# A change to a kernel

A Trainium2 kernel in Tile. Each change is traced through the code before it is run; then its result is given, and at the end why.

## The inputs

From the reference program:

~~~python
D_MODEL = 2048
BATCH = 1
SEQ = 256
DEPTH = 2
N_MIXERS = 4
ROPE_THETA = 500000.0
ROT_FRACTION = 4
NORM_EPS = 1e-6
NEG_INF = -1e30
Q_BLOCK = 128
MOBA_HEADS = D_MODEL // 128
MOBA_HEAD_DIM = 128
MOBA_BLOCK = 256
MOBA_TOPK = 3
MOBA_Q_CHUNK = 32
MLA_HEADS = D_MODEL // 128
MLA_Q_RANK = D_MODEL // 4
MLA_KV_RANK = D_MODEL // 4
MLA_NOPE_DIM = 128
MLA_ROPE_DIM = 64
MLA_V_DIM = 128
SWA_HEADS = D_MODEL // 64
SWA_KV_HEADS = SWA_HEADS // 8
SWA_HEAD_DIM = 64
SWA_WINDOW = 128
DIFF_HEADS = D_MODEL // 256
DIFF_HEAD_DIM = 128
D_FF = ((8 * D_MODEL // 3 + 255) // 256) * 256
CONV_WIDTH = 3
kernel_name = 'hybrid_moba_mla_swa_diff_convffn'
F32 = jnp.float32
~~~

The reference program's inputs, by name, type and shape:

~~~text
x: float32 [1, 256, 2048]
attn_norm: float32 [2, 2048]
ffn_norm: float32 [2, 2048]
moba_wq: float32 [1, 2048, 2048]
moba_wk: float32 [1, 2048, 2048]
moba_wv: float32 [1, 2048, 2048]
moba_gq: float32 [1, 128]
moba_gk: float32 [1, 128]
moba_wo: float32 [1, 2048, 2048]
mla_wq_a: float32 [1, 2048, 512]
mla_g_qa: float32 [1, 512]
mla_wq_b: float32 [1, 512, 3072]
mla_wkv_a: float32 [1, 2048, 576]
mla_g_kva: float32 [1, 512]
mla_wkv_b: float32 [1, 512, 4096]
mla_g_qn: float32 [1, 128]
mla_g_kn: float32 [1, 128]
mla_g_qr: float32 [1, 64]
mla_g_kr: float32 [1, 64]
mla_wo: float32 [1, 2048, 2048]
swa_wq: float32 [0, 2048, 2048]
swa_wk: float32 [0, 2048, 256]
swa_wv: float32 [0, 2048, 256]
swa_gq: float32 [0, 64]
swa_gk: float32 [0, 64]
swa_sinks: float32 [0, 32]
swa_wo: float32 [0, 2048, 2048]
diff_wq: float32 [0, 2048, 2048]
diff_wk: float32 [0, 2048, 2048]
diff_wv: float32 [0, 2048, 2048]
diff_gq: float32 [0, 128]
diff_gk: float32 [0, 128]
diff_lq1: float32 [0, 128]
diff_lk1: float32 [0, 128]
diff_lq2: float32 [0, 128]
diff_lk2: float32 [0, 128]
diff_g_sub: float32 [0, 256]
diff_wo: float32 [0, 2048, 2048]
ffn_w_gate: float32 [2, 2048, 5632]
ffn_w_up: float32 [2, 2048, 5632]
ffn_conv_w: float32 [2, 3, 5632]
ffn_conv_b: float32 [2, 5632]
ffn_w_down: float32 [2, 5632, 2048]
~~~

## The kernel

This version passes the check below. Parts that the changes do not touch are left out, as marked.

~~~python
import math
from contextlib import ExitStack
import numpy as np
import concourse.bass as bass
import concourse.tile as tile
from concourse import mybir
# ... lines 7 to 12 stand in the diff
P = 128
S = 256
D = 2048
NT = S // P
KD = D // P
H = 16
DFF = 5632
NF = DFF // P
EPS = 1e-6
NEG = -1e30
# ... lines 23 to 34 stand in the diff
class Stream:
    def __init__(self, nc, raw_pool, part_pool, units):
        self.nc, self.raw_pool, self.part_pool = nc, raw_pool, part_pool
        self.units = units
        self.pieces = [(u, i, n) for u, (_, k, n) in enumerate(units) for i in range(k)]
        self.raw, self.parts = {}, {}
        self.loaded = self.split_to = 0
    def load(self, upto):
        while self.loaded < min(upto, len(self.units)):
            u = self.loaded
            src, k, n = self.units[u]
            t = self.raw_pool.tile([P, 4 * 512], F32, name="raw")
            self.nc.sync.dma_start(t[:, : k * n], src)
# ... lines 48 to 65 stand in the diff
            u, j, n = self.pieces[i]
            self.load(u + AHEAD_UNITS)
            w = self.raw[u][:, j * n : (j + 1) * n]
            hi = self.part_pool.tile([P, 512], F32R, name="whi")
            lo = self.part_pool.tile([P, 512], F32R, name="wlo")
            self.nc.scalar.copy(hi[:, :n], w)
            self.nc.vector.tensor_tensor(
                lo[:, :n], w, hi[:, :n].bitcast(F32), op=ALU.subtract
            )
            self.parts[i] = (hi, lo, n)
            self.split_to += 1
# ... lines 77 to 79 left out
def trunk(ctx: ExitStack, tc: tile.TileContext, a, out):
    nc = tc.nc
    const = ctx.enter_context(tc.tile_pool(name="const", bufs=1))
    keep = ctx.enter_context(tc.tile_pool(name="keep", bufs=1))
    raw_pool = ctx.enter_context(tc.tile_pool(name="raw", bufs=AHEAD_UNITS))
    part_pool = ctx.enter_context(tc.tile_pool(name="parts", bufs=AHEAD_PIECES + 1))
    small = ctx.enter_context(tc.tile_pool(name="small", bufs=4))
    ps_acc = ctx.enter_context(tc.tile_pool(name="ps_acc", bufs=4, space=PSUM))
    ps_tp = ctx.enter_context(tc.tile_pool(name="ps_tp", bufs=2, space=PSUM))
    ps_sc = ctx.enter_context(tc.tile_pool(name="ps_sc", bufs=2, space=PSUM))
    ctx.enter_context(tc.manual_schedule())
    mm = nc.tensor.matmul
    def units_of(name, n=512):
        w = a[name]
        return [(w[u], w.shape[2] // n, n) for u in range(w.shape[0])]
    def grouped(name, per, g):
        return units_of(name)[g * per : (g + 1) * per]
    units = []
    for g in range(4):
        for name in ("moba_wq", "moba_wk", "moba_wv"):
            units += grouped(name, 4, g)
# ... lines 101 to 111 stand in the diff
    units += units_of("ffn_down1")
    ws = Stream(nc, raw_pool, part_pool, units)
    att = ExitStack()
    att_pool = att.enter_context(tc.tile_pool(name="att", bufs=2))
    xT = keep.tile([P, KD, S], F32, name="xT")
# ... lines 117 to 140 stand in the diff
        out=ident, in_=ident, compare_op=ALU.not_equal, fill=1.0, base=0,
        pattern=[[-1, P]], channel_multiplier=1,
    )
    mhalf = const.tile([P, 64], F32, name="mhalf")
    nc.gpsimd.memset(mhalf, -0.5)
    mask = const.tile([P, 3 * P], F32, name="mask")
    nc.gpsimd.memset(mask, 0.0)
    for c in (0, 2):
# ... lines 149 to 152 left out
    quanta = []
    side, ahead = {}, {}
    def at(q, f, *args):
        side.setdefault(q, []).append((f, args))
    def first(q, f, *args):
        ahead.setdefault(q, []).append((f, args))
    def add(f, *args):
        quanta.append((f, args))
        return len(quanta) - 1
    def tok_major(state, lhs, kt, k_last, t_hi, t_lo, n):
        if kt == 0:
            state["acc"] = [ps_acc.tile([P, 512], F32, name="acc") for _ in range(NT)]
        src = lhs()
        for t in range(NT):
            hi = src[:, kt, t * P : (t + 1) * P]
            lo = src[:, kt, S + t * P : S + (t + 1) * P]
# ... lines 169 to 171 left out
            mm(o, lo, t_hi[:, :n], start=False, stop=kt == k_last)
    def feat_major(state, rhs, k0, k_last, t_hi, t_lo, n):
        if k0 == 0:
            state["acc"] = ps_acc.tile([P, 512], F32, name="acc")
        src, o = rhs(), state["acc"]
        for k in range(n // P):
            kt = k0 + k
            w_hi, w_lo = t_hi[:, k * P : (k + 1) * P], t_lo[:, k * P : (k + 1) * P]
            if kt < k_last:
                mm(o, w_hi, src[:, kt, :], start=kt == 0, stop=False)
                mm(o[:, :S], w_lo, src[:, kt, :S], start=False, stop=False)
# ... lines 183 to 188 stand in the diff
        for k in range(n // P):
            kt = k0 + k
            w_hi, w_lo = t_hi[:, k * P : (k + 1) * P], t_lo[:, k * P : (k + 1) * P]
            mm(o, w_hi, src[:, kt, :S], start=first and k == 0, stop=False, skip_group_check=True)
            mm(o, w_hi, src[:, kt, S:], start=False, stop=False, skip_group_check=True)
            mm(o, w_lo, src[:, kt, :S], start=False, stop=kt == k_last, skip_group_check=True)
    def halves(dst, acc, base=None):
        t = small.tile([P, S], F32, name="half", bufs=2)
        nc.scalar.copy(t, acc[:, S:])
        if base is not None:
            nc.vector.tensor_tensor(t, t, base, op=ALU.add)
        dst = t if dst is None else dst
        nc.vector.tensor_tensor(dst, acc[:, :S], t, op=ALU.add)
        return dst
# ... lines 203 to 228 stand in the diff
            self.rstd_b = spread_rows(self.rstd) if self.spread else None
    def column_rstd(acc, inv_n):
        st = ps_tp.tile([P, 512], F32, name="tp")
        for t in range(NT):
            mm(st[:, t : t + 1], acc[:, t * P : (t + 1) * P], ones, start=True, stop=True)
        ms = small.tile([P, NT], F32, name="ms")
        nc.vector.tensor_scalar(ms, st[:, :NT], inv_n, EPS, op0=ALU.mult, op1=ALU.add)
        r = small.tile([P, NT], F32, name="rstd")
        nc.gpsimd.tensor_tensor(r, ms, mhalf[:, :NT], op=ALU.pow)
        return r
    def spread_rows(r):
        pb = ps_tp.tile([P, 512], F32, name="tp")
        for t in range(NT):
            nc.tensor.transpose(
                pb[:, t * P : (t + 1) * P], r[:, t : t + 1].to_broadcast([P, P]), ident
            )
# ... lines 245 to 268 stand in the diff
                src = self.state["acc"][t][:, : n * dh]
                if self.scale is None:
                    nc.scalar.copy(dst, src)
                else:
                    nc.scalar.activation(dst, src, AF.Copy, scale=self.scale()[:, t : t + 1])
        def squares(self, t):
            for i in range(self.n):
                junk = att_pool.tile([P, P], F32, name="junk", bufs=2)
                nc.vector.tensor_tensor_reduce(
                    out=junk[:, : self.dh], in0=self.x[:, t, i], in1=self.x[:, t, i], scale=1.0,
                    scalar=0.0, op0=ALU.mult, op1=ALU.add, accum_out=self.ss[:, t, i : i + 1],
                )
        def rstd(self):
            n = self.n
            ms = small.tile([P, NT * n], F32, name="hms")
            nc.vector.tensor_scalar(
                ms, self.ss.rearrange("p t n -> p (t n)"), 1.0 / self.dh, EPS,
                op0=ALU.mult, op1=ALU.add,
            )
# ... lines 288 to 293 stand in the diff
                nc.vector.scalar_tensor_tensor(
# ... lines 295 to 319 stand in the diff
            for i in range(2):
                for t in range(NT):
                    c = (i0 + i) * P
                    nc.tensor.transpose(
# ... lines 324 to 335 stand in the diff
            self.oT, self.scale, self.rope = oT, scale, rope
        def scores(self):
            sc = ps_sc.tile([P, 512], F32, name="sc")
            qT, kT, i = self.qT(), self.kT(), self.i
            for q0, n, c in ((0, P, 0), (P, S, P)):
                o = sc[:, c : c + n]
                mm(o, qT[:, i, q0 : q0 + P], kT[:, i, :n], start=True, stop=self.rope is None)
                if self.rope is not None:
                    qr, kr = self.rope()
                    mm(o, qr[:, q0 : q0 + P], kr[:, :n], start=False, stop=True)
            self.sc = sc
        def biased(self):
            self.s = att_pool.tile([P, 3 * P], F32, name="s", bufs=3)
            self.st = small.tile([P, 8], F32, name="sst")
            for c, n, k in ((0, P, 0), (P, S, 1)):
                nc.vector.tensor_tensor_reduce(
                    out=self.s[:, c : c + n], in0=self.sc[:, c : c + n], in1=mask[:, c : c + n],
                    scale=1.0, scalar=-3e38, op0=ALU.add, op1=ALU.max,
# ... lines 354 to 370 left out
        def turn(self):
            tp = ps_tp.tile([P, 512], F32, name="tp")
# ... lines 373 to 375 left out
        def turned(self):
            self.pT = att_pool.tile([P, 3 * P], F32, name="pT", bufs=2)
            nc.scalar.copy(self.pT, self.tp[:, : 3 * P])
        def values(self):
            o = ps_sc.tile([P, 512], F32, name="sc")
            v = self.v()
            vs = slice(self.i * P, (self.i + 1) * P)
            mm(o[:, :S], v[:, 0, vs], self.pT[:, :S], start=True, stop=False)
            mm(o[:, P:S], v[:, 1, vs], self.pT[:, S:], start=False, stop=True)
            self.o = o
        def parted(self):
            oT = self.oT()
            hi, lo = oT[:, self.h, :S], oT[:, self.h, S:]
            nc.scalar.copy(hi, self.o[:, :S])
            nc.vector.tensor_tensor(lo, self.o[:, :S], hi.bitcast(F32), op=ALU.subtract)
        def plan(self, q, q_values):
            at(q, self.scores)
# ... lines 393 to 400 stand in the diff
    env = {}
    def moba_tiles(g):
        if g == 0:
            env["oT"] = att_pool.tile([P, H, 2 * S], F32R, name="oT", bufs=1)
        env["qT", g] = att_pool.tile([P, 4, S], F32, name="qT")
        env["kT", g] = att_pool.tile([P, 4, S], F32, name="kT")
        env["v", g] = att_pool.tile([P, NT, 512], F32, name="v")
    def evac_values(state, key, scale):
        for t in range(NT):
            dst, src = env[key][:, t, :], state["acc"][t][:, :512]
            if scale is None:
                nc.scalar.copy(dst, src)
            else:
                nc.scalar.activation(dst, src, AF.Copy, scale=scale()[:, t : t + 1])
    def plan_heads(q, hs, key, step):
        at(q, hs.evac)
        for t in range(NT):
            at(q + step * (1 + t), hs.squares, t)
        at(q + step * 3, hs.rstd)
        for t in range(NT):
            at(q + step * (5 + t), hs.scaled, t)
            at(q + step * (5 + t), hs.rotate, t)
        for i0 in (0, 2):
# ... lines 424 to 431 stand in the diff
            for kt in range(KD):
                q = add(tok_major, state, lambda: n1.h, kt, KD - 1)
                if g == 0 and kind == "q" and kt + 1 < KD:
                    first(q + 1, n1.scaled, kt + 1)
# ... lines 436 to 451 stand in the diff
                4 * g + i, lambda g=g: env["qT", g], lambda g=g: env["kT", g], lambda g=g: env["v", g],
# ... lines 453 to 465 stand in the diff
            states.setdefault(pr, {})
            fresh = pr not in seen
# ... lines 468 to 480 stand in the diff
    n2 = Norm(C_FN, True)
    plan_wo(n2, WO_ORDER)
    ffn = {}
    def open_ffn(layer):
        if layer == 0:
            att.close()
        else:
            att2.close()
        ffn["stack"] = ExitStack()
        ffn["pool"] = ffn["stack"].enter_context(tc.tile_pool(name=f"ffn{layer}", bufs=2))
        ffn["a"] = ffn["pool"].tile([P, NF, 2 * S], F32R, name="a", bufs=1)
        ffn["g"] = [ffn["pool"].tile([P, S + 2], F32, name=f"g{i}", bufs=1) for i in range(2)]
        for g in ffn["g"]:
            nc.vector.memset(g[:, 0:2], 0.0)
    class FTile:
        def __init__(self, layer, j, norm):
            self.layer, self.j, self.norm = layer, j, norm
            self.gate, self.up = {}, {}
# ... lines 499 to 518 left out
        def scaled(self):
            nc.vector.tensor_tensor(self.c, self.c, self.norm.rstd_b, op=ALU.mult)
# ... lines 521 to 523 left out
        def high(self):
            nc.scalar.copy(ffn["a"][:, self.j, :S], self.c)
        def low(self):
            a_ = ffn["a"]
            nc.vector.tensor_tensor(
                a_[:, self.j, S:], self.c, a_[:, self.j, :S].bitcast(F32), op=ALU.subtract
            )
    def plan_gate_up(layer, norm):
        for j in range(NF):
            f = FTile(layer, j, norm)
            for kind, st in (("g", f.gate), ("u", f.up)):
# ... lines 535 to 537 left out
                if kind == "g":
# ... lines 539 to 544 left out
                    at(q + 4, f.scaled)
                else:
                    at(q, f.product)
                    at(q + 1, f.high)
                    at(q + 2, f.low)
    plan_gate_up(0, n2)
    n3 = Norm(C_AN + KD, False)
# ... lines 552 to 563 stand in the diff
    q_start = len(quanta)
    def open_mla():
        nonlocal att_pool
        ffn["stack"].close()
        att_pool = att2.enter_context(tc.tile_pool(name="att2", bufs=2))
# ... lines 569 to 576 stand in the diff
                env["ckv"][:, t, half * KVN : (half + 1) * KVN], state["acc"][t][:, :KVN],
                AF.Copy, scale=n3.rstd[:, t : t + 1],
            )
    def kva_stats():
# ... lines 581 to 587 stand in the diff
                    accum_out=ss[:, t, k : k + 1],
                )
        ms = small.tile([P, NT * 2], F32, name="kvms")
        nc.vector.tensor_scalar(ms, ss.rearrange("p t k -> p (t k)"), EPS, None, op0=ALU.add)
        env["kvr"] = small.tile([P, NT * 2], F32, name="kvr")
        nc.gpsimd.tensor_tensor(env["kvr"], ms, mhalf[:, : NT * 2], op=ALU.pow)
    def kva_scale():
        r = env["kvr"]
        for t in range(NT):
            c = env["ckv"][:, t]
            nc.vector.tensor_scalar(c[:, :512], c[:, :512], r[:, 2 * t : 2 * t + 1], None, op0=ALU.mult)
# ... lines 599 to 602 left out
    def kva_rotate():
        env["krr"] = att_pool.tile([P, NT, 2, 64], F32, name="krr", bufs=1)
        for t in range(NT):
            x = env["ckv"][:, t, 512:]
            ct = tab[:, T_LC + t * 64 : T_LC + (t + 1) * 64]
            st = tab[:, T_LS + t * 64 : T_LS + (t + 1) * 64]
            t1 = att_pool.tile([P, 64], F32, name="kro1", bufs=2)
            t2 = att_pool.tile([P, 64], F32, name="kro2", bufs=2)
# ... lines 611 to 615 left out
    def kva_turn(r):
        tp = ps_tp.tile([P, 512], F32, name="tp")
# ... lines 618 to 622 left out
        hi, lo = env["ckvT"][:, r, :S], env["ckvT"][:, r, S:]
        nc.scalar.activation(hi, tp[:, :S], AF.Copy, scale=g)
        nc.vector.scalar_tensor_tensor(
            lo, tp[:, :S], g, hi.bitcast(F32), op0=ALU.mult, op1=ALU.subtract
        )
    def kr_turn():
        tp = ps_tp.tile([P, 512], F32, name="tp")
        for t in range(NT):
            nc.tensor.transpose(
                tp[:, t * P : (t + 1) * P], env["krr"][:, t].rearrange("p i d -> p (i d)"), ident
            )
# ... lines 634 to 652 stand in the diff
        src = halves(None, state["acc"])
        hi, lo = env["cqT"][:, r, :S], env["cqT"][:, r, S:]
        nc.scalar.activation(hi, src, AF.Copy, scale=g)
        nc.vector.scalar_tensor_tensor(lo, src, g, hi.bitcast(F32), op0=ALU.mult, op1=ALU.subtract)
        if r == 0:
# ... lines 658 to 664 stand in the diff
        st = ps_tp.tile([P, 512], F32, name="tp")
        for t in range(NT):
            mm(st[:, t : t + 1], cq["acc"][:, t * P : (t + 1) * P], ones, start=True, stop=True)
        ms = small.tile([P, NT], F32, name="cms")
        r = n3.rstd
        nc.vector.tensor_scalar(ms, st[:, :NT], 1.0 / 512, None, op0=ALU.mult)
        nc.vector.tensor_tensor(ms, ms, r, op=ALU.mult)
        nc.vector.tensor_tensor(ms, ms, r, op=ALU.mult)
        nc.vector.tensor_scalar(ms, ms, EPS, None, op0=ALU.add)
        f = small.tile([P, NT], F32, name="cf")
        nc.gpsimd.tensor_tensor(f, ms, mhalf[:, :NT], op=ALU.pow)
        cq["scale"] = small.tile([P, NT], F32, name="cscale", bufs=1)
        nc.vector.tensor_tensor(cq["scale"], f, r, op=ALU.mult)
    for r in range(4):
        state = {}
# ... lines 680 to 726 stand in the diff
                4 * g + i, lambda g=g: env["qT", g], lambda g=g: env["kT", g], lambda g=g: env["v", g],
                i, lambda: env["oT"], MLA_SCALE,
# ... lines 729 to 735 stand in the diff
    plan_down_feat(None)
    assert len(quanta) == len(ws.pieces), (len(quanta), len(ws.pieces))
    for f, args in side.pop(-1):
        f(*args)
# ... lines 740 to 746 stand in the diff
    for q in sorted(side):
        for g, gargs in side[q]:
            g(*gargs)
    ffn["stack"].close()
def wo_order(opened):
    order = []
    for lo, hi in ((0, opened), *((j, j + 2) for j in range(opened, KD, 2))):
        if hi - lo > 2:
            for kqs in ((0, 1), (2,), (3,)):
                order += [(j, kq) for j in range(lo, hi) for kq in kqs]
# ... lines 757 to 776 left out
def _columns(v):
    return v.reshape(-1, P).T
def _rotary(rot):
    half = rot // 2
# ... lines 781 to 786 left out
def _layout(i):
# ... lines 788 to 796 left out
    for layer in range(2):
        o[f"ffn_down{layer}"] = _by_feature(f["ffn_w_down"][layer])
    o["mla_wkv_a"] = _by_token(f["mla_wkv_a"][0], KVN)
    o["mla_wq_a"] = _by_feature(f["mla_wq_a"][0])
    wqb = f["mla_wq_b"][0].reshape(512, H, 192)
    o["mla_wqn"] = _by_token(np.ascontiguousarray(wqb[:, :, :128]).reshape(512, -1))
    o["mla_wqr"] = _by_token(np.ascontiguousarray(wqb[:, :, 128:]).reshape(512, -1))
# ... lines 804 to 814 stand in the diff
    o["tab"] = np.ascontiguousarray(np.concatenate([mc, ms, lc, ls], 1).astype(np.float32))
    return o
def kernel(**inputs):
    import concourse.bacc as bacc
    from concourse.bass_utils import run_bass_kernel_spmd
    nc = bacc.Bacc("TRN2", target_bir_lowering=False, num_devices=1)
    arrays, aps = {}, {}
# ... lines 822 to 832 left out
~~~

## The check

Each version is built for the chip and then run in the instruction-level simulator with its race detector on. The run must end, and the outputs must be finite and agree with the reference within bounds. A version can fail by a data race, a semaphore race, a deadlock, NaN or inf, wrong values, a read of memory that it has not written, or a refusal by the build. The simulator fills memory that was never written with NaN and refuses most reads of bytes that still belong to an earlier tile. Tile gives a tile its slot at its first write; tiles of one tag take their slots in the order in which the code first writes them, while other ready work may be reordered; a deadlock over slots is found when the kernel is built.

## Change 1, to the kernel above

~~~diff
--- before.py
+++ after.py
@@ -7,6 +7,7 @@
 from concourse._compat import with_exitstack
 F32 = mybir.dt.float32
 F32R = mybir.dt.float32r
+BF16 = mybir.dt.bfloat16
 AF = mybir.ActivationFunctionType
 ALU = mybir.AluOpType
 PSUM = bass.MemoryType.PSUM
@@ -23,12 +24,13 @@
 MOBA_SCALE = 128 ** -0.5
 MLA_SCALE = 192 ** -0.5
 KVN = 288
-C_AN, C_FN, C_GQA, C_GKVA, C_CW, C_CB = 0, 32, 64, 68, 72, 72 + 6 * NF
+C_AN, C_FN, C_GQA, C_GKVA, C_GQN, C_GKN, C_CW = 0, 32, 64, 68, 72, 73, 74
+C_CB = C_CW + 6 * NF
 C_END = C_CB + 2 * NF
 T_MC, T_MS, T_LC, T_LS = 0, 64, 128, 256
 T_END = 384
-G_Q, G_K, G_QN, G_KN, G_QR, G_KR = 0, 128, 256, 384, 512, 576
-G_END = 640
+G_Q, G_K, G_QR, G_KR = 0, 128, 256, 320
+G_END = 384
 AHEAD_UNITS = 3
 AHEAD_PIECES = 5
 WO_OPEN = 8
@@ -48,18 +50,18 @@
             self.raw[u] = t
             self.loaded += 1
     def begin(self, load_x):
-        src, k, n = self.units[0]
-        t = self.raw_pool.tile([P, 4 * 512], F32, name="raw")
-        for i, step in enumerate(((0, 1), (1, 2), (2, 4), (4, 6))):
-            load_x(*step)
-            self.nc.sync.dma_start(t[:, i * n : (i + 1) * n], src[:, i * n : (i + 1) * n])
-        self.raw[0] = t
-        self.loaded = 1
-        load_x(6, 8)
-        self.load(2)
-        load_x(8, 12)
-        self.load(3)
-        load_x(12, 16)
+        ends = (1, 2, 3, 4, 6, 6, 8, 8, 10, 10, 13, 16)
+        at = 0
+        for u in range(AHEAD_UNITS):
+            src, k, n = self.units[u]
+            self.raw[u] = t = self.raw_pool.tile([P, 4 * 512], F32, name="raw")
+            for i in range(k):
+                self.nc.sync.dma_start(t[:, i * n : (i + 1) * n], src[:, i * n : (i + 1) * n])
+                end = ends[u * k + i]
+                if end > at:
+                    load_x(at, end)
+                    at = end
+        self.loaded = AHEAD_UNITS
     def split(self, upto):
         while self.split_to < min(upto, len(self.pieces)):
             i = self.split_to
@@ -101,11 +103,13 @@
     units += units_of("moba_wo")
     units += units_of("ffn_gu0")
     units += units_of("ffn_down0")
+    units += units_of("mla_wq_a")
+    units += grouped("mla_wqr", 1, 0)
     units += units_of("mla_wkv_a", KVN)
-    units += units_of("mla_wq_a")
-    units += units_of("mla_wqr")
     for g in range(4):
-        for name in ("mla_wkn", "mla_wqn", "mla_wv"):
+        if g == 1:
+            units += grouped("mla_wqr", 1, 1)
+        for name in ("mla_wkn", "mla_wqn", "mla_wv") if g else ("mla_wqn", "mla_wkn", "mla_wv"):
             units += grouped(name, 1, g)
     units += units_of("mla_wo")
     units += units_of("ffn_gu1")
@@ -117,24 +121,29 @@
     par = const.tile([P, C_END], F32, name="par")
     ones = const.tile([P, 1], F32, name="ones")
     nc.gpsimd.memset(ones, 1.0)
+    zeros = const.tile([P, 512], BF16, name="zeros")
+    nc.vector.memset(zeros, 0.0)
+    idle = ps_sc.tile([P, 512], F32, name="sc")
+    for _ in range(9):
+        mm(idle, zeros[:, :P], zeros, start=True, stop=True)
     warm = const.tile([P, 1], F32, name="warm")
     nc.scalar.activation(warm, ones, AF.Square)
     nc.scalar.dma_start(par[:, :C_CW], a["par"][:, :C_CW])
     ws.begin(lambda j0, j1: nc.sync.dma_start(xT[:, j0:j1, :], a["xT"][:, j0:j1, :]))
-    nc.sync.dma_start(par[:, C_CW:], a["par"][:, C_CW:])
     tab = const.tile([P, T_END], F32, name="tab")
-    nc.sync.dma_start(tab, a["tab"])
     gains = const.tile([P, G_END], F32, name="gains")
-    for off, name in (
-        (G_Q, "moba_gq"), (G_K, "moba_gk"), (G_QN, "mla_g_qn"), (G_KN, "mla_g_kn"),
-        (G_QR, "mla_g_qr"), (G_KR, "mla_g_kr"),
-    ):
-        src = a[name]
-        n = src.shape[1]
-        nc.sync.dma_start(
-            gains[:, off : off + n],
-            bass.AP(tensor=src.tensor, offset=src.offset, ap=[[0, P], [1, n]]),
-        )
+    def load_constants():
+        nc.sync.dma_start(par[:, C_CW:], a["par"][:, C_CW:])
+        nc.sync.dma_start(tab, a["tab"])
+        for off, name in (
+            (G_Q, "moba_gq"), (G_K, "moba_gk"), (G_QR, "mla_g_qr"), (G_KR, "mla_g_kr"),
+        ):
+            src = a[name]
+            n = src.shape[1]
+            nc.sync.dma_start(
+                gains[:, off : off + n],
+                bass.AP(tensor=src.tensor, offset=src.offset, ap=[[0, P], [1, n]]),
+            )
     ident = const.tile([P, P], F32, name="ident")
     nc.gpsimd.memset(ident, 0.0)
     nc.gpsimd.affine_select(
@@ -183,6 +192,8 @@
             else:
                 mm(o[:, :S], w_lo, src[:, kt, :S], start=False, stop=False)
                 mm(o, w_hi, src[:, kt, :], start=False, stop=True)
+    def open_half(state):
+        state["acc"] = ps_acc.tile([P, 512], F32, name="acc")
     def feat_half(state, rhs, k0, k_last, first, t_hi, t_lo, n, half):
         src = rhs()
         o = state["acc"][:, half * S : (half + 1) * S]
@@ -203,26 +214,41 @@
     class Norm:
         def __init__(self, gain_col, spread):
             self.gain_col, self.spread = gain_col, spread
-            self.h = None
-        def scaled(self, j):
+            self.h, self.sq = None, {}
+        def high(self, j):
             if self.h is None:
                 self.h = keep.tile([P, KD, 2 * S], F32R, name="h")
             g = par[:, self.gain_col + j : self.gain_col + j + 1]
-            xj = xT[:, j, :]
+            nc.scalar.activation(self.h[:, j, :S], xT[:, j, :], AF.Copy, scale=g)
+        def low(self, j):
+            g = par[:, self.gain_col + j : self.gain_col + j + 1]
             hi, lo = self.h[:, j, :S], self.h[:, j, S:]
-            nc.scalar.activation(hi, xj, AF.Copy, scale=g)
-            nc.vector.scalar_tensor_tensor(lo, xj, g, hi.bitcast(F32), op0=ALU.mult, op1=ALU.subtract)
+            nc.vector.scalar_tensor_tensor(
+                lo, xT[:, j, :], g, hi.bitcast(F32), op0=ALU.mult, op1=ALU.subtract
+            )
+        def scaled(self, j):
+            self.high(j)
+            self.low(j)
         def square(self, j):
             if j == 0:
                 self.acc = small.tile([P, S], F32, name="nacc", bufs=1)
                 nc.scalar.activation(self.acc, xT[:, j, :], AF.Square)
             else:
-                sq = small.tile([P, S], F32, name="nsq", bufs=2)
-                nc.scalar.activation(sq, xT[:, j, :], AF.Square)
-                nc.vector.tensor_tensor(self.acc, self.acc, sq, op=ALU.add)
-        def part(self, j):
-            self.scaled(j)
+                self.sq[j] = small.tile([P, S], F32, name="nsq", bufs=3)
+                nc.scalar.activation(self.sq[j], xT[:, j, :], AF.Square)
+        def total(self, j):
+            if j:
+                nc.vector.tensor_tensor(self.acc, self.acc, self.sq.pop(j), op=ALU.add)
+        def plan(self, q, j):
+            at(q, self.high, j)
+            at(q, self.square, j)
+            at(q + 1, self.low, j)
+            at(q + 1, self.total, j)
+        def now(self, j):
+            self.high(j)
             self.square(j)
+            self.low(j)
+            self.total(j)
         def sums(self):
             self.rstd = column_rstd(self.acc, 1.0 / D)
         def rows(self):
@@ -245,24 +271,25 @@
         rb = small.tile([P, S], F32, name="rstd_b", bufs=1)
         nc.scalar.copy(rb, pb[:, :S])
         return rb
-    def residual(state, j, norm, half):
+    def residual(state, j, half):
         nc.vector.tensor_tensor(
             xT[:, j, :], xT[:, j, :], state["acc"][:, half * S : (half + 1) * S], op=ALU.add
         )
-        norm.part(j)
-    def residual_halves(state, j, norm):
+    def residual_halves(state, j):
         halves(xT[:, j, :], state["acc"], xT[:, j, :])
-        if norm is not None:
-            norm.part(j)
-        else:
-            nc.sync.dma_start(out[:, j, :], xT[:, j, :])
+    def store(j):
+        nc.sync.dma_start(out[:, j, :], xT[:, j, :])
     class Heads:
-        def __init__(self, state, n_heads, dh, gain, rot, tabs, scale):
+        def __init__(self, state, n_heads, dh, gain, rot, tabs, scale, gain_column=None):
+            self.gain_column = gain_column
             self.state, self.n, self.dh, self.gain = state, n_heads, dh, gain
             self.rot, self.tabs, self.scale = rot, tabs, scale
         def evac(self):
             n, dh = self.n, self.dh
-            self.x = att_pool.tile([P, NT, n, dh], F32, name="qk", bufs=3)
+            if dh == P:
+                self.x = att_pool.tile([P, NT, n, dh], F32, name="qk", bufs=2)
+            else:
+                self.x = att_pool.tile([P, NT, n, dh], F32, name="qr", bufs=1)
             self.ss = small.tile([P, NT, n], F32, name="ss")
             for t in range(NT):
                 dst = self.x[:, t].rearrange("p n d -> p (n d)")
@@ -288,6 +315,13 @@
             self.r = small.tile([P, NT * n], F32, name="hr")
             nc.gpsimd.tensor_tensor(self.r, ms, mhalf[:, : NT * n], op=ALU.pow)
         def scaled(self, t):
+            if self.gain_column is not None:
+                r = self.r[:, t * self.n : (t + 1) * self.n]
+                nc.vector.tensor_tensor(
+                    self.x[:, t], self.x[:, t], r[:, :, None].to_broadcast([P, self.n, self.dh]),
+                    op=ALU.mult,
+                )
+                return
             g = gains[:, self.gain : self.gain + self.dh]
             for i in range(self.n):
                 c = t * self.n + i
@@ -295,25 +329,34 @@
                     self.x[:, t, i], self.x[:, t, i], self.r[:, c : c + 1], g,
                     op0=ALU.mult, op1=ALU.mult,
                 )
-        def rotate(self, t):
+        def scaled_only(self, t, heads):
+            for i in heads:
+                c = t * self.n + i
+                nc.scalar.activation(
+                    self.x[:, t, i], self.x[:, t, i], AF.Copy, scale=self.r[:, c : c + 1]
+                )
+        def rotate(self, t, stages=(0, 1)):
             if not self.rot:
                 return
             n, rot = self.n, self.rot
             hf = rot // 2
-            C, Sn = self.tabs
-            ct = tab[:, C + t * rot : C + (t + 1) * rot]
-            st = tab[:, Sn + t * rot : Sn + (t + 1) * rot]
+            tb, C, Sn = self.tabs
+            ct = tb[:, C + t * rot : C + (t + 1) * rot]
+            st = tb[:, Sn + t * rot : Sn + (t + 1) * rot]
             x = self.x[:, t]
-            t1 = att_pool.tile([P, 16 * 32], F32, name="ro1", bufs=2)
-            t2 = att_pool.tile([P, 16 * 32], F32, name="ro2", bufs=2)
-            t1 = t1[:, : n * rot].rearrange("p (n r) -> p n r", n=n)
-            t2 = t2[:, : n * rot].rearrange("p (n r) -> p n r", n=n)
             def over(s):
                 return s[:, None, :].to_broadcast([P, n, s.shape[1]])
-            nc.vector.tensor_tensor(t1, x[:, :, :rot], over(ct), op=ALU.mult)
-            nc.vector.tensor_tensor(t2[:, :, :hf], x[:, :, hf:rot], over(st[:, :hf]), op=ALU.mult)
-            nc.vector.tensor_tensor(t2[:, :, hf:], x[:, :, :hf], over(st[:, hf:]), op=ALU.mult)
-            nc.vector.tensor_tensor(x[:, :, :rot], t1, t2, op=ALU.add)
+            def part(name):
+                r = att_pool.tile([P, 16 * 32], F32, name=name, bufs=2)
+                return r[:, : n * rot].rearrange("p (n r) -> p n r", n=n)
+            if 0 in stages:
+                t1, t2 = self.rot_parts = part("ro1"), part("ro2")
+                nc.vector.tensor_tensor(t1, x[:, :, :rot], over(ct), op=ALU.mult)
+                nc.vector.tensor_tensor(t2[:, :, :hf], x[:, :, hf:rot], over(st[:, :hf]), op=ALU.mult)
+            if 1 in stages:
+                t1, t2 = self.rot_parts
+                nc.vector.tensor_tensor(t2[:, :, hf:], x[:, :, :hf], over(st[:, hf:]), op=ALU.mult)
+                nc.vector.tensor_tensor(x[:, :, :rot], t1, t2, op=ALU.add)
         def turned(self, dst, pair, i0):
             tp = ps_tp.tile([P, 512], F32, name="tp")
             flat = self.x.rearrange("p t n d -> p t (n d)")
@@ -324,12 +367,13 @@
                         tp[:, (i * NT + t) * P : (i * NT + t + 1) * P], flat[:, t, c : c + P], ident
                     )
             pair["tp"] = tp
-        def turned_out(self, dst, pair, i0, engine):
+        def turned_out(self, dst, pair, i0):
             o = dst[:, i0 : i0 + 2, :].rearrange("p a s -> p (a s)")
-            if engine == "v":
-                nc.vector.tensor_copy(o, pair["tp"])
+            if self.gain_column is None:
+                nc.scalar.copy(o, pair["tp"])
             else:
-                nc.scalar.copy(o, pair["tp"])
+                c = self.gain_column
+                nc.scalar.activation(o, pair["tp"], AF.Copy, scale=par[:, c : c + 1])
     class Head:
         def __init__(self, h, qT, kT, v, i, oT, scale, rope=None):
             self.h, self.qT, self.kT, self.v, self.i = h, qT, kT, v, i
@@ -393,8 +437,8 @@
             at(q, self.biased)
             at(q + 1, self.exps)
             at(q + 2, self.normal)
-            at(q + 4, self.turn)
-            at(q + 4, self.turned)
+            at(q + 5, self.turn)
+            at(q + 5, self.turned)
             at(q_values, self.values)
             at(q_values, self.parted)
     n1 = Norm(C_AN, False)
@@ -424,8 +468,9 @@
             pair = {}
             at(q + step * 9 + i0 // 2, lambda hs=hs, p=pair, i0=i0, key=key: hs.turned(env[key], p, i0))
             at(q + step * 9 + i0 // 2,
-               lambda hs=hs, p=pair, i0=i0, key=key: hs.turned_out(env[key], p, i0, "a"))
+               lambda hs=hs, p=pair, i0=i0, key=key: hs.turned_out(env[key], p, i0))
     at(-1, n1.scaled, 0)
+    at(9, load_constants)
     for g in range(4):
         for kind in "qkv":
             state = {}
@@ -436,16 +481,17 @@
                 if g == 0 and kind == "k" and kt < 12:
                     for j in range(kt * 4 // 3, (kt + 1) * 4 // 3):
                         at(q, n1.square, j)
+                        at(q + 1, n1.total, j)
             if g == 0 and kind == "q":
-                at(q + 13, n1.sums)
+                at(q + 14, n1.sums)
             if kind == "q":
                 at(q, moba_tiles, g)
             if kind == "v":
                 at(q, evac_values, state, ("v", g), lambda: n1.rstd)
                 q_v = q
             else:
-                hs = Heads(state, 4, P, G_Q if kind == "q" else G_K, 32, (T_MC, T_MS), lambda: n1.rstd)
-                plan_heads(q + (0 if g else 14 if kind == "q" else 8), hs, ("qT" if kind == "q" else "kT", g), 1)
+                hs = Heads(state, 4, P, G_Q if kind == "q" else G_K, 32, (tab, T_MC, T_MS), lambda: n1.rstd)
+                plan_heads(q + (0 if g else 15 if kind == "q" else 9), hs, ("qT" if kind == "q" else "kT", g), 1)
                 q_k = q
         for i in range(4):
             hd = Head(
@@ -453,13 +499,12 @@
                 i, lambda: env["oT"], MOBA_SCALE,
             )
             q0 = q_k + (12 if g else 20) + (2 * i if g == 3 else 3 * i)
-            hd.plan(q0, max(q0 + 6, q_v + 2 + i))
+            hd.plan(q0, max(q0 + 7, q_v + 2 + i))
     def plan_wo(norm, order):
         states = {}
         seen = set()
-        def begin(pr):
-            states[pr]["acc"] = ps_acc.tile([P, 512], F32, name="acc")
         done = {}
+        ready = []
         last = None
         for j, kq in order:
             pr = j // 2
@@ -468,13 +513,22 @@
             seen.add(pr)
             def work(t_hi, t_lo, n, j=j, kq=kq, pr=pr, fresh=fresh):
                 if fresh:
-                    begin(pr)
+                    open_half(states[pr])
                 feat_half(states[pr], lambda: env["oT"], 4 * kq, KD - 1, fresh, t_hi, t_lo, n, j % 2)
             last = add(work)
             done[j] = done.get(j, 0) + 1
             if done[j] == 4 and done.get(j ^ 1, 0) == 4:
-                for i, jj in enumerate((j & ~1, j | 1)):
-                    at(last + i, residual, states[pr], jj, norm, jj % 2)
+                for jj in (j & ~1, j | 1):
+                    at(last, residual, states[pr], jj, jj % 2)
+                    ready.append((last, jj))
+        nxt = 0.0
+        for i, (q, jj) in enumerate(ready):
+            nxt = max(nxt, q + 1)
+            if i < KD - 2:
+                norm.plan(int(nxt), jj)
+                nxt += 2.5
+            else:
+                at(int(nxt) - 1, norm.now, jj)
         at(last + 3, norm.sums)
         at(last + 4, norm.rows)
         return last
@@ -552,12 +606,27 @@
     def plan_down_feat(norm):
         for j in range(KD):
             st = {}
+            tail = norm is None and j == KD - 1
+            if tail:
+                first(len(quanta), open_half, st)
             for kq in range(NF // 4):
-                q = add(lambda t_hi, t_lo, n, st=st, kq=kq: feat_major(
-                    st, lambda: ffn["a"], 4 * kq, NF - 1, t_hi, t_lo, n))
-            at(q, residual_halves, st, j, norm)
-        if norm is not None:
-            at(q + 3, norm.sums)
+                if tail:
+                    q = add(lambda t_hi, t_lo, n, st=st, kq=kq: feat_half(
+                        st, lambda: ffn["a"], 4 * kq, NF - 1, kq == 0, t_hi, t_lo, n, 0))
+                else:
+                    q = add(lambda t_hi, t_lo, n, st=st, kq=kq: feat_major(
+                        st, lambda: ffn["a"], 4 * kq, NF - 1, t_hi, t_lo, n))
+            if tail:
+                at(q, residual, st, j, 0)
+            else:
+                at(q, residual_halves, st, j)
+            if norm is None:
+                at(q, store, j)
+            elif j < KD - 1:
+                norm.plan(q + 2, j)
+            else:
+                at(q, norm.now, j)
+                at(q + 3, norm.sums)
         return q
     plan_down_feat(n3)
     att2 = ExitStack()
@@ -569,8 +638,8 @@
         env["ckv"] = att_pool.tile([P, NT, 2 * KVN], F32, name="ckv", bufs=1)
         env["ckvT"] = att_pool.tile([P, 4, 2 * S], F32R, name="ckvT", bufs=1)
         env["cqT"] = att_pool.tile([P, 4, 2 * S], F32R, name="cqT", bufs=1)
-        env["kr"] = [att_pool.tile([P, S], F32, name=f"kr{i}", bufs=1) for i in range(2)]
         env["oT"] = att_pool.tile([P, H, 2 * S], F32R, name="oT", bufs=1)
+        env["qrT"] = att_pool.tile([P, 8, S], F32, name="qrT", bufs=1)
     def kva_evac(state, half):
         for t in range(NT):
             nc.scalar.activation(
@@ -581,7 +650,7 @@
         ss = small.tile([P, NT, 2], F32, name="kvss")
         for t in range(NT):
             for k, (lo, hi) in enumerate(((0, 512), (512, 576))):
-                junk = att_pool.tile([P, 512], F32, name="kvjunk", bufs=1)
+                junk = att_pool.tile([P, 512], F32, name="kvjunk", tag="ro1", bufs=2)
                 nc.vector.tensor_tensor_reduce(
                     out=junk[:, : hi - lo], in0=env["ckv"][:, t, lo:hi], in1=env["ckv"][:, t, lo:hi],
                     scale=1.0 / (hi - lo), scalar=0.0, op0=ALU.mult, op1=ALU.add,
@@ -634,19 +703,6 @@
         for i in range(2):
             nc.gpsimd.memset(env["kr"][i], 0.0)
             nc.vector.tensor_copy(env["kr"][i][i * 64 : (i + 1) * 64, :], tp[i * 64 : (i + 1) * 64, :S])
-    for half in range(2):
-        state = {}
-        for kt in range(KD):
-            q = add(tok_major, state, lambda: n3.h, kt, KD - 1)
-            if half == 0 and kt == 0:
-                at(q, open_mla)
-        at(q, kva_evac, state, half)
-    at(q + 1, kva_stats)
-    at(q + 4, kva_scale)
-    at(q + 5, kva_rotate)
-    for r in range(4):
-        at(q + 6 + r, kva_turn, r)
-    at(q + 10, kr_turn)
     cq = {}
     def cq_part(state, r):
         g = par[:, C_GQA + r : C_GQA + r + 1]
@@ -658,7 +714,7 @@
             cq["acc"] = att_pool.tile([P, S], F32, name="cacc", bufs=1)
             nc.scalar.activation(cq["acc"], src, AF.Square)
         else:
-            sq = small.tile([P, S], F32, name="nsq", bufs=2)
+            sq = small.tile([P, S], F32, name="nsq", bufs=3)
             nc.scalar.activation(sq, src, AF.Square)
             nc.vector.tensor_tensor(cq["acc"], cq["acc"], sq, op=ALU.add)
     def cq_sums():
@@ -680,47 +736,80 @@
         for kq in range(4):
             q = add(lambda t_hi, t_lo, n, st=state, kq=kq: feat_major(
                 st, lambda: n3.h, 4 * kq, KD - 1, t_hi, t_lo, n))
+            if r == 0 and kq == 0:
+                at(q, open_mla)
         at(q, cq_part, state, r)
     at(q + 2, cq_sums)
-    def open_room():
-        env["room"] = keep.tile([P, 32, S], F32, name="room", tag="h")
-        env["qrT"] = env["room"][:, 0:8]
-    at(q, open_room)
-    for u in range(2):
+    def gained_tables():
+        gt = env["gtab"] = att_pool.tile([P, 2 * NT, 64], F32, name="gtab", bufs=1)
+        g = gains[:, G_QR : G_QR + 64]
+        def over(s):
+            return s[:, None, :].to_broadcast([P, NT, s.shape[1]])
+        tc_ = tab[:, T_LC : T_LC + NT * 64].rearrange("p (t r) -> p t r", t=NT)
+        ts_ = tab[:, T_LS : T_LS + NT * 64].rearrange("p (t r) -> p t r", t=NT)
+        nc.vector.tensor_tensor(gt[:, :NT], tc_, over(g), op=ALU.mult)
+        nc.vector.tensor_tensor(gt[:, NT:, :32], ts_[:, :, :32], over(g[:, 32:]), op=ALU.mult)
+        nc.vector.tensor_tensor(gt[:, NT:, 32:], ts_[:, :, 32:], over(g[:, :32]), op=ALU.mult)
+    at(q_start + 20, gained_tables)
+    def rotary_queries(u, step):
         state = {}
         for kt in range(4):
             q = add(tok_major, state, lambda: env["cqT"], kt, 3)
-        hs = Heads(state, 8, 64, G_QR, 64, (T_LC, T_LS), lambda: cq["scale"])
+        hs = Heads(state, 8, 64, None, 64, None, lambda: cq["scale"])
+        def rotate(t, stage):
+            hs.tabs = (env["gtab"].rearrange("p a r -> p (a r)"), 0, NT * 64)
+            hs.rotate(t, (stage,))
         at(q, hs.evac)
         for t in range(NT):
-            at(q + 1 + t, hs.squares, t)
-        at(q + 2, hs.rstd)
-        for t in range(NT):
-            at(q + 4 + t, hs.scaled, t)
-            at(q + 5 + t, hs.rotate, t)
+            at(q + step * (1 + t), hs.squares, t)
+        at(q + step * 3, hs.rstd)
+        for t in range(NT):
+            for half in range(2):
+                at(q + step * (6 + 2 * t + half), hs.scaled_only, t, range(4 * half, 4 * half + 4))
+            at(q + step * (8 + 2 * t), rotate, t, 0)
+            at(q + step * (9 + 2 * t), rotate, t, 1)
         for i0 in (0, 2):
             pair = {}
-            at(q + 8 + i0 // 2, lambda hs=hs, p=pair, i0=i0, u=u: hs.turned(None, p, i0))
-            at(q + 8 + i0 // 2, lambda hs=hs, p=pair, i0=i0, u=u: hs.turned_out(
-                env["qrT"][:, 4 * u : 4 * u + 4], p, i0, "a"))
+            at(q + step * 14 + i0 // 2, lambda p=pair, i0=i0: hs.turned(None, p, i0))
+            at(q + step * 14 + i0 // 2, lambda p=pair, i0=i0: hs.turned_out(
+                env["qrT"][:, 4 * u : 4 * u + 4], p, i0))
+    rotary_queries(0, 2)
+    for half in range(2):
+        state = {}
+        for kt in range(KD):
+            q = add(tok_major, state, lambda: n3.h, kt, KD - 1)
+        at(q, kva_evac, state, half)
+    def open_room():
+        env["room"] = keep.tile([P, 32, S], F32, name="room", tag="h")
+        env["kr"] = [env["room"][:, 28 + i] for i in range(2)]
+    at(q, open_room)
+    at(q, kva_stats)
+    at(q + 3, kva_scale)
+    at(q + 7, kva_rotate)
+    for r in range(4):
+        at(q + 3 + r // 2, kva_turn, r)
+    at(q + 9, kr_turn)
     def mla_tiles(g):
         i = 4 * (g % 2)
-        env["qT", g] = env["room"][:, 8 + i : 12 + i]
-        env["kT", g] = env["room"][:, 16 + i : 20 + i]
-        env["v", g] = env["room"][:, 24 + i : 28 + i].rearrange("p (t c) s -> p t (c s)", t=NT)
+        env["qT", g] = env["room"][:, i : 4 + i]
+        env["kT", g] = env["room"][:, 8 + i : 12 + i]
+        i = 4 * (g % 3)
+        env["v", g] = env["room"][:, 16 + i : 20 + i].rearrange("p (t c) s -> p t (c s)", t=NT)
     for g in range(4):
-        for kind in "kqv":
+        if g == 1:
+            rotary_queries(1, 2)
+        for kind in "kqv" if g else "qkv":
             state = {}
             for kt in range(4):
                 q = add(tok_major, state, lambda kind=kind: env["cqT" if kind == "q" else "ckvT"], kt, 3)
-            if kind == "k":
+            if kind == ("k" if g else "q"):
                 at(q, mla_tiles, g)
             if kind == "v":
                 at(q, evac_values, state, ("v", g), None)
             else:
                 q_q = q
-                hs = Heads(state, 4, P, G_QN if kind == "q" else G_KN, 0, None,
-                           (lambda: cq["scale"]) if kind == "q" else None)
+                hs = Heads(state, 4, P, None, 0, None, (lambda: cq["scale"]) if kind == "q" else None,
+                           C_GQN if kind == "q" else C_GKN)
                 plan_heads(q, hs, ("qT" if kind == "q" else "kT", g), 1)
         for i in range(4):
             hd = Head(
@@ -729,7 +818,7 @@
                 rope=lambda h=4 * g + i: (env["qrT"][:, h // 2, :], env["kr"][h % 2]),
             )
             q0 = q_q + 11 + 3 * i
-            hd.plan(q0, q0 + 6)
+            hd.plan(q0, q0 + 7)
     n4 = Norm(C_FN + KD, True)
     plan_wo(n4, WO_ORDER2)
     plan_gate_up(1, n4)
@@ -740,7 +829,7 @@
     for q, (f, args) in enumerate(quanta):
         for g, gargs in ahead.pop(q, []):
             g(*gargs)
-        ws.split(q + min(1 + q // 3, AHEAD_PIECES))
+        ws.split(q + min(1 + q // 6, AHEAD_PIECES))
         f(*args, *ws.take(q))
         for g, gargs in side.pop(q, []):
             g(*gargs)
@@ -804,11 +893,12 @@
     wkvb = f["mla_wkv_b"][0].reshape(512, H, 256)
     o["mla_wkn"] = _by_token(np.ascontiguousarray(wkvb[:, :, :128]).reshape(512, -1))
     o["mla_wv"] = _by_token(np.ascontiguousarray(wkvb[:, :, 128:]).reshape(512, -1))
-    for n in ("moba_gq", "moba_gk", "mla_g_qn", "mla_g_kn", "mla_g_qr", "mla_g_kr"):
+    for n in ("moba_gq", "moba_gk", "mla_g_qr", "mla_g_kr"):
         o[n] = f[n]
     o["par"] = np.ascontiguousarray(np.concatenate(
         [_columns(f["attn_norm"].reshape(-1)), _columns(f["ffn_norm"].reshape(-1)),
          _columns(f["mla_g_qa"][0]), _columns(f["mla_g_kva"][0]),
+         _columns(f["mla_g_qn"][0]), _columns(f["mla_g_kn"][0]),
          _columns(f["ffn_conv_w"].reshape(-1)), _columns(f["ffn_conv_b"].reshape(-1))], 1))
     mc, ms = _rotary(32)
     lc, ls = _rotary(64)
~~~

### Trace

1. Hunks in order.
 - `BF16`: a name. Constants: `C_GQN, C_GKN = 72, 73`, `C_CW` 72→74, gains 640→384 columns.
 - `begin`: the first three units are loaded piece by piece, interleaved with `xT` slices.
 - `units`: `mla_wq_a`, one `mla_wqr` unit, `mla_wkv_a`; the second `mla_wqr` unit comes before group 1; group 0 is q, k, v.
 - `zeros`, `idle`: nine bf16 matmuls into tag `sc`. `load_constants` moves to quantum 9.
 - `Norm` is split into high/low/square/total, `nsq` bufs 3. `residual` loses its norm call; `store` is new.
 - `Heads`: `qk` bufs 2, new tag `qr` bufs 1, `gain_column`, staged `rotate`. `turn` moves to +5, values to +7.
 - MoBA offsets move by one; `plan_wo` paces the norms; the last down tile uses `feat_half`.
 - MLA: `qrT` in `att2`, `kr` in `room`, `kvjunk` shares tag `ro1`, `gtab` is new. `split` uses `q // 6`. Layout gains two par columns.

2. `begin`. `ends[u * k + i]` with k = 4 indexes 0..11. x ranges are 0-1, 1-2, 2-3, 3-4, 4-6, none, 6-8, none, 8-10, none, 10-13, 13-16, so all 16 slices load. Three raw tiles meet `bufs=AHEAD_UNITS` = 3.

3. Warm-up. `zeros` is written by VectorE before PE reads it. Each output is 512 fp32 = 2 KiB, one bank, and every matmul starts its own group. `idle` is never read. PSUM is 4+2+2 = 8 banks, unchanged.

4. Constants. `par[:, :C_CW]` loads 74 columns at once, including 72 and 73. `np.concatenate` gives 32+32+4+4+1+1 = 74 columns before the convolution weights, matching `C_CW`. `tab` and `gains` load at 9; the first reader, `scaled` of group 0 q, has base 15+15 = 30 and runs at 35. No early read.

5. n1 statistics. k quanta are 16..31; kt = 11 is 27, its `total` 28; `n1.sums` is 15+14 = 29; `evac` 30. The q accumulators (two of four `acc` slots) are free by 30, before v opens two at 32; k's go at 31+9 = 40, before 48.

6. Does `qk` bufs 2 starve? MoBA q: 30 to its last turn at 40; k: 40 to 50; next 63. For MLA, take the first group-0 quantum as 0: evacuations are q 3, k 7, then k/q at 19/23, 31/35, 43/47. The last turn is evac+10: 13, 17, 29, 33, 41, 45. Every third use starts after the matching release. `qr`: rotary 1 evacuates at 15 and turns at 43 and 44; rotary 0 ended before 0.

7. Head buffers. Group 3 of MoBA spaces heads by 2; `s` lives from q0 to q0+5, so at q0 = 4 heads 0, 2, 4 are live: exactly three; head 0 turns at 5 before head 6 starts. `pT` lives two quanta and has two slots; the older head's values come first at a shared quantum.

8. `plan_wo`. If eight features are opened first (the value of `WO_ORDER2` is left out), pairs finish at 25, 27, 29, 31, 39, 47, 55, 63. Running `nxt`: 26, 28.5, 31, … 43.5, 46, 48.5, 51, 53.5, 56, 58.5; the last two get max(61, 64) - 1 = 63. Each follows its residual, which was appended earlier. j = 0 is first, so `acc` exists. Gate/up begins at 64, after all of `h`. The last head's values land at q_q+27; the kq = 3 reads begin at q_q+5+24 = q_q+29, so `oT` is written. Accumulators: four pairs, four slots.

9. Down tail. `first(len(quanta), open_half, st)` runs before the first piece. `feat_half` with half 0 starts once, at kq = 0 k = 0, and adds hi·hi, hi·lo, lo·hi into 256 columns. `residual` reads those columns; `store` follows it. For layer 0, `norm.plan(q + 2, j)` ends before the next 11-piece tile; j = 15 uses `now` at q.

10. MLA order from `q_start`. Quanta 0..15 are wq_a, with `open_mla` at 0 before `cq_part` at 3. `n3.sums` is at 2, `cq_sums` at 17, rotary 0 evacuates at 19, gtab at 20, rotations at 35..41, turns at 47, 48. wkv_a is 20..51. Pieces match units: 16, 4, 32, 12, 4, 36.

11. Does group 0 k read `ckvT` early? Scale is at 54, turns at 54, 54, 55, 55; k starts at 56. Scale was appended first at 54. `kva_rotate` 58, `kr_turn` 60; first scores at 52+18 = 70. Closed.

12. `room` opens after the last `n3.h` reader. qT uses rows 0-7, kT 8-15, v 16-27, kr 28-29. Group 2 qT writes at 44 (relative), after group 0 scores end at 27. Group 3 v writes at 51, after group 0 values end at 34. Group 2 scores start at 46, after rotary 1 turns at 43, 44. n4.h waits for room, whose last value read is q_q+27, before the first norm at q_q+31.

13. Gains. `gt[:, NT:, :32]` takes sine times `g[:, 32:]`, pairing with `x[:, :, hf:rot]`; the other half mirrors it. `turned_out` scales by a per-partition gain after the transpose, where partitions are dimensions. ScalarE takes a per-partition pointer scale per the Trainium skill's page on activation LUTs. `kvjunk` is 512 columns like `ro1`, and rotary 0 has released both slots.

14. Space, during MLA. xT 16384, h 32768, const 8192, raw 24576, parts 24576, small about 8992: 115488. att2: ckv 4608, ckvT and cqT 16384, oT 32768, qrT 8192, qk 8192, qr 4096, gtab 1024, ro1/ro2 8192, junk 1024, cacc 1024, s 4608, pT 3072, krr and kro 2048: 95232. Sum 210720. The Trainium skill's SBUF page gives about 208 KiB usable, so about 2,100 remain. The FFN stack has 115488 + 90112 + 2112 = 207712 plus its left-out tiles, which must fit in about 5,100. Those lines, and part of the head code, are left out; printed tiles fit.

15. Weighing. No order, slot or value fault survives. The riskiest new access is the `room` tile carrying `kr` and all groups, closed by `at(q, open_room)` after the last `n3.h` quantum and the index spacing in `mla_tiles`. The residual risk is space: a refusal by the build if the unprinted tiles exceed the small margin. The forecast is a pass.

Verdict before the run: it passes the check (chance of passing: 80 in 100).

### Result

The version passed the check.

## Why change 1 passed

A near version read memory that it had not written, or went out of bounds:

~~~text
RuntimeError: Attempt to read data for sbuf tensor ckvT_11891 (id: 2191) accessed memory that's potentially conflicting with
  - a_4365 (line 542, id: 840)
~~~

From that version to this one (the hunks that bear on the fault; 11 others are left out):

~~~diff
--- before.py
+++ after.py
@@ -771,10 +784,10 @@
         env["kr"] = [env["room"][:, 28 + i] for i in range(2)]
     at(q, open_room)
-    at(q + 1, kva_stats)
-    at(q + 4, kva_scale)
-    at(q + 5, kva_rotate)
+    at(q, kva_stats)
+    at(q + 3, kva_scale)
+    at(q + 7, kva_rotate)
     for r in range(4):
-        at(q + 6 + r, kva_turn, r)
-    at(q + 10, kr_turn)
+        at(q + 3 + r // 2, kva_turn, r)
+    at(q + 9, kr_turn)
     def mla_tiles(g):
         i = 4 * (g % 2)
~~~

The risk lies in the MLA front end, where `ckvT` is written by side work and soon read. Counting quanta from `q_start`, `mla_wkv_a` ends at q = 51, group 0's `qkv` order puts queries at 52 to 55, and keys read `ckvT` rows 0 to 3 at 56 to 59. Side work of a quantum is issued after that quantum's matmuls.

In this version `at(q + 3 + r // 2, kva_turn, r)` writes the rows at 54, 54, 55 and 55, and `at(q + 3, kva_scale)` is registered first at 54. Every row is written before its read.

The near version had `at(q + 6 + r, kva_turn, r)`: by this version's count of the key quanta, row r was written after quantum 57 + r and read at 56 + r, so each write came in the quantum after its read. The message reports exactly a read of `ckvT` finding bytes of `a`, the FFN tile that `ffn["stack"].close()` had released. Which row it met is likely row 0.

The rule comes from the code's issue order together with the checker's refusal to read bytes still belonging to an earlier tile. In the kernel before change 1 the same late line stood; the 16 quanta of `mla_wq_a` and 8 of `mla_wqr` between `mla_wkv_a` and the first keys protected it.

On a chip. No chip run of this version is shown, and a pass in the simulator leaves that open.

The trace in hindsight. Step 11 decided it: turns at 54, 54, 55, 55 against keys from 56 is the exact order the near version broke. One clause is false, without effect on the verdict: step 9 says that `norm.plan(q + 2, j)` ends before the next 11-piece tile, but it runs at q + 2 and q + 3, inside that tile's quanta q + 1 to q + 11; it is done before that tile's own residual. Step 15 named `room` as riskiest, while the shown failure was on `ckvT`, which step 11 had already closed. Step 8 assumed eight opened features for `WO_ORDER2`, whose line is left out, and step 14 rested partly on unprinted tiles; the pass settles that the build found space and that no such line broke this run.

To carry over. When weight groups are reordered under a hand-written schedule, recompute for each operand tile the quantum of its last write and of its first read, remembering that side work is issued after its own quantum's matmuls.
